# A change to a kernel

A Trainium2 kernel in Tile for eight cores. Each change is traced through the code before it is run; then its result is given, and at the end why.

## The inputs

From the reference program:

~~~python
D_MODEL = 2048
BATCH = 1
SEQ = 1024
DEPTH = 1
DEC_BATCH = 1
DEC_SEQ = 512
PAST_LEN = 128
N_META = 16
MIX_WIDTH = D_MODEL
F_GROUPS = 4
F_GROUP_DIM = 128
F_WIDTH = F_GROUPS * F_GROUP_DIM
MLA_HEADS = 8
Q_LORA = 768
KV_LORA = 512
QK_NOPE = 128
QK_ROPE = 64
V_HEAD = 128
MLA_WIDTH = MLA_HEADS * V_HEAD
ROPE_THETA = 10000.0
DIFF_HEADS = 4
DIFF_QK = 64
DIFF_V = 2 * DIFF_QK
DIFF_WIDTH = DIFF_HEADS * DIFF_V
REL_BUCKETS = 32
REL_MAX_DIST = 128
Q_BLOCK = 128
NORM_EPS = 1e-6
IN_SIZES = [F_WIDTH, Q_LORA, KV_LORA, QK_ROPE,
            DIFF_HEADS * 2 * DIFF_QK, DIFF_HEADS * 2 * DIFF_QK, DIFF_WIDTH, MIX_WIDTH]
IN_WIDTH = sum(IN_SIZES)
IN_SPLITS = [int(v) for v in np.cumsum(IN_SIZES[:-1])]
kernel_name = 'hybrid_fnet_mla_diffattn_encoder'
_drawn_inputs = setup_float32
def setup_float32(seed: int = 0) -> dict:
    key = jax.random.key(0)
    ks = jax.random.split(key, 20)
    nrm = jax.random.normal
    f32 = jnp.float32
    return {
        'x_prompt': nrm(ks[0], (BATCH, SEQ, D_MODEL), f32),
        'x_sample': nrm(ks[1], (DEC_BATCH, DEC_SEQ, D_MODEL), f32),
        'meta_tokens': nrm(ks[2], (N_META, D_MODEL), f32),
        'rel_bias': 0.1 * nrm(ks[3], (REL_BUCKETS, DIFF_HEADS), f32),
        'final_norm': 1.0 + 0.01 * nrm(ks[4], (D_MODEL,), f32),
        'norm_w': 1.0 + 0.01 * nrm(ks[5], (DEPTH, D_MODEL), f32),
        'w_in': nrm(ks[6], (DEPTH, D_MODEL, IN_WIDTH), f32) * D_MODEL ** -0.5,
        'w_fmix': nrm(ks[7], (DEPTH, F_GROUPS, F_GROUP_DIM, F_GROUP_DIM), f32) * F_GROUP_DIM ** -0.5,
        'q_norm': 1.0 + 0.01 * nrm(ks[8], (DEPTH, Q_LORA), f32),
        'w_uq': nrm(ks[9], (DEPTH, Q_LORA, MLA_HEADS * (QK_NOPE + QK_ROPE)), f32) * Q_LORA ** -0.5,
        'kv_norm': 1.0 + 0.01 * nrm(ks[10], (DEPTH, KV_LORA), f32),
        'w_ukv': nrm(ks[11], (DEPTH, KV_LORA, MLA_HEADS * (QK_NOPE + V_HEAD)), f32) * KV_LORA ** -0.5,
        'lam_q1': 0.1 * nrm(ks[12], (DEPTH, DIFF_QK), f32),
        'lam_k1': 0.1 * nrm(ks[13], (DEPTH, DIFF_QK), f32),
        'lam_q2': 0.1 * nrm(ks[14], (DEPTH, DIFF_QK), f32),
        'lam_k2': 0.1 * nrm(ks[15], (DEPTH, DIFF_QK), f32),
        'diff_norm': 1.0 + 0.01 * nrm(ks[16], (DEPTH, DIFF_V), f32),
        'w_o': nrm(ks[17], (DEPTH, MIX_WIDTH, D_MODEL), f32) * MIX_WIDTH ** -0.5,
    }
def setup_float32(seed=0):
    import zlib
    import numpy as np
    out = dict(_drawn_inputs(seed))
    spreads = {}
    factors = {'rel_bias': 12.562,
     'final_norm': 187.014,
     'norm_w': 8.0,
     'q_norm': 28.314,
     'kv_norm': 30.299,
     'lam_q1': 3.529,
     'lam_q2': 200.0,
     'diff_norm': 200.0}
    for name, (base, spread) in spreads.items():
        noise = np.random.default_rng([zlib.crc32(name.encode()), seed]).standard_normal(out[name].shape)
        drawn = base * np.exp(spread * noise) if base else spread * noise
        out[name] = __import__('jax').numpy.asarray(drawn.astype(out[name].dtype))
    for name, factor in factors.items():
        out[name] = (out[name] * factor).astype(out[name].dtype)
    return out
def setup_inputs():
    return {k: jnp.asarray(v).astype(jnp.bfloat16) for k, v in setup_float32(0).items()}
~~~

## The kernel

This version passes the check below. Parts that the changes do not touch are left out, as marked.

~~~python
import numpy as np
import concourse.bass as bass
import concourse.tile as tile
from concourse import mybir
BF = mybir.dt.bfloat16
F16 = mybir.dt.float16
F32 = mybir.dt.float32
I32 = mybir.dt.int32
ACT = mybir.ActivationFunctionType
OP = mybir.AluOpType
AX = mybir.AxisListType
GROUPS = [list(range(8))]
C8 = ("core_a", "core_b", "hbm")
NP_, NS_ = 1040, 528
OFF = 1100
FLEN = 2304
QSCALE = 1.0 / np.sqrt(192.0)
def input_shard_spec():
    return {
        "x_prompt": (None, C8, None),
        "x_sample": (None, C8, None),
        "w_uq": (None, None, C8),
        "w_ukv": (None, None, C8),
        "rel_bias": (None, ("core_a", "core_b")),
        "w_fmix": (None, ("core_a", "core_b"), None, None),
    }
def _bucket(rel):
    n = np.abs(rel)
    large = 8 + sum((n >= t).astype(np.int64) for t in (12, 16, 23, 32, 46, 64, 91))
    return (rel > 0) * 16 + np.where(n < 8, n, large)
def _rope(pos):
    inv = np.float32(10000.0) ** (-np.arange(0, 64, 2, dtype=np.float32) / np.float32(64))
    ang = (pos.astype(np.float32)[:, None] * inv[None, :]).astype(np.float32)
    c, s = np.cos(ang).T, np.sin(ang).T
    return np.concatenate([c, c, -s, s], 0)
def _seq_table(n, nt, tiles):
    t = np.arange(1, nt + 1)
    pos = np.concatenate([np.arange(16, n), np.arange(16)])
    ang = 2 * np.pi * ((pos[:, None] * t[None, :]) % n) / n
    sc = 0.5 / np.sqrt(n)
    out = np.zeros((2, tiles * 128, nt), np.float32)
    out[0, :n] = np.cos(ang) * sc
    out[1, :n] = -np.sin(ang) * sc
    return out.reshape(2 * tiles, 128, nt).astype(np.float16)
# ... lines 45 to 77 left out
def kernel(tc, ins, outs):
    nc = tc.nc
    V, S, PE, G = nc.vector, nc.scalar, nc.tensor, nc.gpsimd
    pid = nc.sync.partition_id()
    par = pid % 2
    C = {n: nc.inline_tensor(a, name="c_" + n) for n, a in _consts().items()}
    w_in = ins["w_in"][0].rearrange("(k p) c -> p k c", p=128)
    frow = nc.dram_tensor("frow_scratch", [1, FLEN], F16)
    with tc.sbuf_pool(name="sb", bufs=1) as sb, tc.psum_pool(name="ps", bufs=2) as ps, tc.manual_schedule():
        cur = {}
        def at(base):
            cur["o"] = base
        def T(name, shape, dt, bufs=1, tag=None, offset=None):
            size = int(np.prod(shape[1:])) * {BF: 2, F16: 2, F32: 4, I32: 4}[dt]
            size = (size + 31) // 32 * 32
            o = cur["o"] if offset is None else offset
            t = sb.tile(shape, dt, name=name, offset=o, bufs=bufs, **({"tag": tag} if tag else {}))
            if offset is None:
                cur["o"] = o + size * bufs
            return t
        def pS(dt=F32):
            return ps.tile([128, 1024], F32, name="pS", tag="S")
        flip = [0]
        def pXT(tag, dt=F32):
            return ps.tile([128, 512 if dt == F32 else 1024], dt, name="p" + tag + str(dt)[-3:], tag=tag, bufs=1)
        def pT(dt=F32):
            flip[0] ^= 1
            return pXT("XT"[flip[0]], dt)
        def pA(dt=F32):
            return ps.tile([128, 512 if dt == F32 else 1024], dt, name="pA" + str(dt)[-3:], tag="A")
        def dep(ins, on):
            tc.add_manual_dep(ins.ins, on.ins.name, mybir.DependencyInfo(mybir.DependencyClass.Sync, mybir.DependencyReason.DATA))
# ... lines 110 to 112 left out
        callP = T("callP", [128, 8, 11, 128], F16)
        rcvfg = T("rcvfg", [128, 8, 3, 2, 64], BF)
        NJ = [64, 64, 32, 32]
        rcvmd = [T(f"rcvmd{i}", [128, 8, 2, 64], BF) for i in range(2)]
        rcvd = T("rcvd", [128, 8, 64], BF)
        rcvm = [T(f"rcvm{i}", [128, 8, 32], BF) for i in range(2)]
        WOWN = cur["o"]
        wv = T("wv", [128, 16, 130], BF)
        wqk = T("wqk", [128, 16, 128], BF)
# ... lines 122 to 124 left out
        RA = cur["o"]
        PERS = RA + 65536
# ... lines 127 to 130 left out
        identb = T("identb", [128, 128], BF)
        onesb = T("onesb", [128, 128], BF)
# ... lines 133 to 138 left out
        gD = T("gD", [128, 1], F32)
# ... lines 140 to 149 left out
        krS = T("krS", [128, 8, 64], F16)
        krP = T("krP", [128, 8, 128], F16)
        fgsrc = T("fgsrc", [128, 8, 3, 2, 64], BF)
        TBP = T("TBP", [128, 1872], BF)
        TBS0 = cur["o"]
        TBS = T("TBS", [128, 912], BF)
        NSM = 32
# ... lines 157 to 159 left out
        def sm():
            nsm[0] += 1
            return sb.tile([128, 4], F32, name=f"sm{nsm[0]}", tag="small", bufs=NSM, offset=cur_small)
# ... lines 163 to 168 left out
        CSQ = cur["o"]
# ... lines 170 to 173 left out
        NWC = 6
        WCOFF = cur["o"]
# ... lines 176 to 186 left out
        HP = T("HP", [128, 1872], F16, offset=ohoff)
        HS = T("HS", [128, 912], F16, offset=ohoff + 3744)
# ... lines 189 to 195 left out
        SY = nc.sync
        def load_wc(k):
            t = sb.tile([128, 1408], BF, name=f"wc{k}", tag="wc", bufs=NWC, offset=WCOFF)
            d = nc.sync.dma_start(out=t[:, 0:1344], in_=w_in[:, k, 512:1856])
            wc.append(t)
            return d
# ... lines 202 to 208 left out
        G.memset(mh[:], -0.5)
        def rsqrt(v, y, sc, eps):
            G.tensor_scalar(y, v, sc, eps, OP.mult, OP.add)
            G.tensor_tensor(y, y, mh[:, 0:1].to_broadcast(list(y.shape)), OP.pow)
            return y
# ... lines 214 to 224 left out
        for x, np_, lo, dg in ((xa, 80, 0, diag[0]), (xb, 128, 80, diag[1])):
# ... lines 226 to 238 left out
        def kcopy(k, E_):
            E_.tensor_copy(wc[k][:, 1344:1376], wc[k][:, 1312:1344])
            E_.tensor_copy(wc[k][:, 1376:1408], wc[k][:, 1280:1312])
# ... lines 242 to 252 left out
        cc = b1.__enter__()
        def gather(cc, i, out, in_, pat="R p k f -> S p R k f"):
            inc = cc.remote_dma_broadcast_einops(out, in_, remote_sem=cc.sems[i], repeat=pat)
            tr = cc.last_trigger
            cc.wait_inc(cc.sems[i], inc, acquire=[out])
            return tr
        def a2a(cc, i, out, in_, pat):
            inc = cc.remote_dma_broadcast_einops(out, in_, remote_sem=cc.sems[i], rearrange=pat)
            cc.wait_inc(cc.sems[i], inc, acquire=[out])
        def gather2(i, out, lo):
            tr, inc = [], 0
            for z in range(2):
                ks = slice(z * 8, z * 8 + 8)
                inc += cc.remote_dma_broadcast_einops(out[:, :, ks, :], hown[:, ks, lo:lo + 64], remote_sem=cc.sems[i], repeat="R p k f -> S p R k f")
                tr.append(cc.last_trigger)
            cc.wait_inc(cc.sems[i], inc, acquire=[out])
            return tr[0]
        gather2(0, hall[0][:], 0)
# ... lines 271 to 296 left out
        def bias1():
            for n in range(5):
                w = min(512, FLEN - n * 512)
                p = pA()
                PE.matmul(p[0:1, 0:w], rb[:], oh[:, n * 512:n * 512 + w], start=True, stop=True)
                S.copy(oh[0:1, n * 512:n * 512 + w], p[0:1, 0:w])
            nc.sync.dma_start(out=frow[:], in_=oh[0:1, :])
            for tl, wd, w0, st in ((HP, 1872, 848, 128), (HS, 912, 400, 64)):
                for hf in range(2):
                    nc.sync.dma_start(out=tl[hf * 64:(hf + 1) * 64, :], in_=bass.AP(frt, OFF - w0 - 63 - st * hf, [[1, 64], [1, wd]]))
        def table(dst, src, rv, a, b, copy):
            p = pS()
            for n in range(a, b, 512):
                w = min(512, b - n)
                PE.matmul(p[:, n - a:n - a + w], rv[:], src[:, n:n + w], start=True, stop=True)
            copy(dst[:, a:b], p[:, 0:b - a])
# ... lines 313 to 317 left out
        def cslot(j):
            b = banks[j // 2]
            return b[:, (j % 2) * 208:(j % 2) * 208 + 208]
        def cstep(k):
            if k >= 4:
                kcopy(k, G)
            for j in range(11):
                PE.matmul(cslot(j), wc[k][:, j * 128:(j + 1) * 128], hown[:, k, :],
                          start=(k == 0 and j % 2 == 0), stop=(k == 15), skip_group_check=True)
        th_off = RA
        nat = lambda c: slice(None) if c == 0 else slice((c - 1) * 64, c * 64)
        def gate(p, out, views):
            t = sb.tile([128, 512], F32, name="th_", tag="th", bufs=2, offset=th_off)
            S.activation(t[:], p[:, :], ACT.Tanh, scale=0.5)
            for o_, i_ in views:
                V.scalar_tensor_tensor(o_(out), i_(t[:]), 1.0, i_(p[:, :]), OP.add, OP.mult)
        def col(w, c):
            p = pA()
            for k in range(16):
                PE.matmul(p[:, :], w[:, k, :], hall[c][:, :, k, :], start=(k == 0), stop=(k == 15))
            return p
        def r8(a):
            return a.rearrange("p (r j) -> p r j", r=8)
        def qviews(c):
            if c < 2:
                return [(lambda a: a, lambda a: a)]
            return [(lambda a, h=h: a[:, h * 256:(h + 1) * 256].rearrange("p (r j) -> p r j", r=8),
                     lambda a, h=h: a.rearrange("p (r j) -> p r j", r=8)[:, :, h * 32:(h + 1) * 32]) for h in range(2)]
        def col_qk(c, p=None):
            p = p or col(wqk, c)
            for o_, i_ in qviews(c):
                S.activation(o_(qk[c][:]), i_(p[:, :]), ACT.Copy, scale=0.125)
            kd = kdS if c == 0 else kdP
            V.tensor_copy(r8(kd[0:64, 16:])[:, :, nat(c)], r8(p[64:128, :]))
# ... lines 352 to 357 left out
        def fold_u():
            V.scalar_tensor_tensor(wuF[:, :, 1:64], wu[:, :, 127:64:-1], coef[:, 2:3], wu[:, :, 1:64], OP.mult, OP.add)
            V.tensor_copy(wuF[:, :, 0:1], wu[:, :, 0:1])
        def r4(a):
            return a.rearrange("p (r j) -> p r j", r=4)
        def col_u(c):
            p = pA()
            for k in range(16):
                for h in range(2):
                    PE.matmul(p[h * 64:(h + 1) * 64, 0:256], wuF[:, k, 0:64], hall[c][:, 4 * h:4 * h + 4, k, :], start=(k == 0), stop=(k == 15))
            S.copy(r4((uS if c == 0 else uP)[:])[:, :, nat(c)], r4(p[:, 0:256]))
        def col_gm(c):
            gate(col(wgm, c), gm[c][:], qviews(c))
        def col_gfd(c):
            gate(col(wgfd, c), fgsrc[:, :, c, 1, :], [(lambda a: a, r8)])
# ... lines 373 to 414 left out
        for lo, hi, dst in ((0, 64, cS), (80, 208, cP), (64, 80, cM)):
# ... lines 416 to 464 left out
        col_gfd(2)
        def vd_tiles(dst, slot, lts):
            p = pT()
            for t, (a0, r0, a1, r1) in enumerate(lts):
                for k in range(16):
                    PE.matmul(p[0:64, t * 129:(t + 1) * 129], a0[:, r0, k, :], wv[:, k, 0:129], start=(k == 0), stop=(k == 15))
                    PE.matmul(p[64:128, t * 129:(t + 1) * 129], a1[:, r1, k, :], wv[:, k, 0:129], start=(k == 0), stop=(k == 15))
            pv = p[:, 0:258].rearrange("p (a b) -> p a b", a=2)
            S.copy(dst, pv[:, :, 0:128])
            V.tensor_copy(u64[:, slot:slot + 2].unsqueeze(2), pv[:, :, 128:129])
        def vd_P(n):
            vd_tiles(vdP[:, 2 * n:2 * n + 2, :], 4 + 2 * n, [(hall[1], t, hall[2], t) for t in (2 * n, 2 * n + 1)])
# ... lines 477 to 481 left out
        sgn = coef[:, 2:3]
        def outer(dst, np_, slot, n):
            G.tensor_tensor(dst, u64[0:np_, slot:slot + n].unsqueeze(2).to_broadcast([np_, n, 128]), a64b[0:np_, :].unsqueeze(1).to_broadcast([np_, n, 128]), OP.mult)
        def fx(a):
# ... lines 486 to 504 left out
        def seq_S():
            p = pT()
            for t in range(5):
                PE.matmul(p[:, 0:264], xfS[:, t, :] if t < 4 else xfM[:], tabS[:, t, :], start=(t == 0), stop=(t == 4))
            S.copy(yfP[:, 0:249], p[:, 15:264])
            V.tensor_scalar(yfP[:, 249:512], p[:, 262::-1], sgn, None, OP.mult)
            G.tensor_copy(fgsrc[:, :, 0, 0, :], r8(yfP[:, 0:512]))
        def seq_P():
            p = pS()
            for t in range(9):
                lt = xfP[:, t, :] if t < 8 else xfM[:]
                PE.matmul(p[:, 0:512], lt, tabP[:, t, 0:512], start=(t == 0), stop=(t == 8))
                PE.matmul(p[:, 512:520], lt, tabP[:, t, 512:520], start=(t == 0), stop=(t == 8))
            S.copy(yfQ[:, 0:505], p[:, 15:520])
            V.tensor_scalar(yfQ[:, 505:1024], p[:, 518::-1], sgn, None, OP.mult)
            G.tensor_copy(fgsrc[:, :, 1:3, 0, :], yfQ[:].rearrange("p (r c j) -> p r c j", r=8, c=2))
            a2a(cc, 5, rcvfg[:].rearrange("p r c k j -> p r (c k j)"), fgsrc[:].rearrange("p r c k j -> p r (c k j)"), "R p S f -> S p R f")
# ... lines 522 to 528 left out
        def load_wo(z):
            w_ = T("wo_a" if z == 0 else "wo_b", [128, 8, 2048], BF, offset=RA + 32768 * z)
            for k in range(0, 8, 2):
                nc.sync.dma_start(out=w_[:, k:k + 2, :], in_=wo_d[:, 8 * z + k:8 * z + k + 2, :])
            wo.append(w_)
        wo = []
        def vd_S(h):
            vd_tiles(vdS[:, 2 * h:2 * h + 2, :], 2 * h, [(hall[0], 2 * t, hall[0], 2 * t + 1) for t in (2 * h, 2 * h + 1)])
# ... lines 537 to 543 left out
        HH = T("HH", [128, 1584], F16, offset=ohoff)
        rev4 = T("rev4", [128, 128], F16, offset=ohoff + 3200)
        nc.sync.dma_start(out=rev4[:], in_=C["rev4"][:])
        for r in range(4):
            nc.sync.dma_start(out=HH[r * 32:(r + 1) * 32, :], in_=bass.AP(frt, OFF - 624 - 31 - 128 * r, [[1, 32], [1, 1584]]))
        at(0)
        qn = [T(f"qn{c}", [128, 512], F16) for c in range(3)]
        qr = [T(f"qr{c}", [128, 512], F16) for c in range(3)]
        knS = T("knS", [128, 512], F16)
        vS = T("vS", [128, 4, 128], F16)
        knM = T("knM", [128, 16], F16)
        vM = T("vM", [128, 128], F16)
        knP = T("knP", [128, 1024], F16)
        vP = T("vP", [128, 8, 128], F16)
        TBH = T("TBH", [128, 1584], BF)
        assert cur["o"] <= 16384
        G.memset(vM[:], 0.0)
        def meta_kv():
            p = pA()
            for k in range(4):
                PE.matmul(p[:, 0:16], wkvF[:, k, 0:128], cM[:, 6 + k, :], start=(k == 0), stop=(k == 3))
            S.copy(knM[:], p[:, 0:16])
            p = pA()
            for k in range(4):
                PE.matmul(p[0:16, 0:128], cM[:, 6 + k, :], wkvF[:, k, 128:256], start=(k == 0), stop=(k == 3))
            S.copy(vM[0:16, :], p[0:16, 0:128])
# ... lines 570 to 586 left out
        def kS_up():
            p = pT()
            for k in range(4):
                PE.matmul(p[:, :], wkvF[:, k, 0:128], callS[:, :, 6 + k, :], start=(k == 0), stop=(k == 3))
            V.tensor_copy(knS[:], p[:, :])
            G.tensor_copy(krS[:], callS[:, :, 10, :])
        def vS_up():
            p = pT()
            for t in range(4):
                for k in range(4):
                    for e in range(2):
                        PE.matmul(p[e * 64:(e + 1) * 64, t * 128:(t + 1) * 128], callS[:, 2 * t + e, 6 + k, :], wkvF[:, k, 128:256], start=(k == 0), stop=(k == 3))
            V.tensor_copy(vS[:].rearrange("p a b -> p (a b)"), p[:, :])
        def kP_up(n):
            p = pT()
            for k in range(4):
                PE.matmul(p[:, :], wkvF[:, k, 0:128], callP[:, 4 * n:4 * n + 4, 6 + k, :], start=(k == 0), stop=(k == 3))
            S.copy(knP[:, n * 512:(n + 1) * 512], p[:, :])
        def vP_up(h):
            p = pT()
            for t in range(4):
                for k in range(4):
                    PE.matmul(p[:, t * 128:(t + 1) * 128], callP[:, 4 * h + t, 6 + k, :], wkvF[:, k, 128:256], start=(k == 0), stop=(k == 3))
            V.tensor_copy(vP[:, 4 * h:4 * h + 4, :].rearrange("p a b -> p (a b)"), p[:, :])
        def pb_zero():
            for b in Pb:
                G.memset(b[:, 1040:1152], 0.0)
        def krP_up():
            G.tensor_copy(krP[:], callP[:, :, 10, :])
# ... lines 616 to 622 left out
        at(49152)
        PBS0 = cur["o"]
        PbS = [T(f"PbS{i}", [128, 640], F16) for i in range(3)]
        SMO = cur["o"]
        at(SMO + 2560)
        mdsrc = [T(f"mdsrc{i}", [128, 8, 2, NJ[i]], BF) for i in range(2)]
        assert cur["o"] <= 60416
        at(60416)
        dsrc = T("dsrc", [128, 8, 64], BF)
        msrc = [T(f"msrc{i}", [128, 8, 32], BF) for i in range(2)]
        ZT0 = cur["o"]
        zt = T("zt", [128, 1024], F32)
        og = T("og", [128, 1024], BF)
        XRES0 = cur["o"]
        xres = T("xres", [128, 1024], BF)
        gfn = T("gfn", [128, 1024], BF)
        YK0 = cur["o"]
        at(YK0 + 512)
        DSUM0 = cur["o"]
        at(DSUM0 + 512)
        dsq = T("dsq", [128, 4, 64], BF)
        dg = T("dg", [128, 256], F16)
        dva = T("dva", [128, 4], F32)
        dvb = T("dvb", [128, 4], F32)
        DS2 = cur["o"]
        LATE = DS2 + 1024
# ... lines 649 to 654 left out
        ogall = [T(f"ogall{i}", [128, 8, 1024], BF) for i in range(2)]
# ... lines 656 to 659 left out
        def wb(ch, i):
            return 400 - 128 * i if ch == 0 else 848 - 256 * i if ch == 1 else 624 - 64 - 32 * (ch - 2) - 512 * i
        TBs = [TBS, TBP, TBH, TBH]
        def qsl(ch, i):
            o = 256 * (ch - 2) if ch >= 2 else 0
            return min(ch, 2), slice(o + i * 128, o + (i + 1) * 128)
        MO = [0, 512, 1024, 1280]
        def attend_meta(ch):
            SEQ = ch == 0
            kd, TB = (kdS if SEQ else kdP), TBs[ch]
            ni = NJ[ch] // 16
            pm = pT()
            for i in range(ni):
                c, qs = qsl(ch, i)
                PE.matmul(pm[:, i * 16:(i + 1) * 16], qn[c][:, qs], knM[:], start=True, stop=False)
                PE.matmul(pm[:, i * 16:(i + 1) * 16], qr[c][:, qs], cM[:, 10, :], start=False, stop=True)
            for i in range(ni):
                c, qs = qsl(ch, i)
                PE.matmul(pm[:, 64 + i * 16:64 + (i + 1) * 16], qk[c][:, qs], kd[:, 0:16], start=True, stop=True)
            smm = sb.tile([128, ni, 16], F32, name=f"smm{ch}", offset=SMO + MO[ch])
            smd = sb.tile([128, ni, 16], F32, name=f"smd{ch}", offset=SMO + MO[ch] + 64 * ni)
            V.tensor_copy(smm[:].rearrange("p a b -> p (a b)"), pm[:, 0:16 * ni])
            for i in range(ni):
                V.tensor_tensor(smd[:, i, :], pm[:, 64 + i * 16:64 + (i + 1) * 16], TB[:, wb(ch, i) - 16:wb(ch, i)], OP.add)
            mm = T(f"mm{ch}", [128, ni], F32, offset=SMO + 2304 + 64 * ch)
            md = T(f"md{ch}", [128, ni], F32, offset=SMO + 2336 + 64 * ch)
            V.tensor_reduce(mm[:], smm[:], AX.X, OP.max)
            V.tensor_reduce(md[:], smd[:], AX.X, OP.max)
            meta[ch] = ((smm, mm), (smd, md))
        class Unit:
            pass
        units = []
        order = [(ch, i, kind) for ch in range(2) for i in range(4) for kind in range(2)]
        order += [(ch, i, kind) for kind in (1, 0) for ch in (2, 3) for i in range(2)]
        nk = [0, 0]
        for ch, i, kind in order:
            u = Unit()
            u.ch, u.i, u.kind, u.n = ch, i, kind, len(units)
# ... lines 698 to 703 left out
        def st_scores(u):
# ... lines 705 to 709 left out
            P_ = u.P = (PbS if u.SEQ else Pb)[u.n % 3]
# ... lines 711 to 719 left out
            else:
# ... lines 721 to 724 left out
                TB = TBs[ch]
# ... lines 726 to 730 left out
        def st_exp(u):
            nx, ls, nm = u.nx, u.ls, u.nm
            if u.kind == 1:
                S.activation(u.P[:, 0:nx + 16], u.src, ACT.Exp, bias=nm[:, 0:1], accum_out=ls[:, 2:3])
            else:
                S.activation(u.P[:, 0:nx], u.src, ACT.Exp, bias=nm[:, 0:1], accum_out=ls[:, 0:1])
                S.activation(u.P[:, nx:nx + 16], u.smet[:, u.i, :], ACT.Exp, bias=nm[:, 0:1], accum_out=ls[:, 1:2])
        held = [False]
        def st_trA(u):
            PT = u.PT = PTt[u.n % 2]
            n1 = min(5, u.nt + 1)
            pt = pXT("T", F16)
            for t in range(n1):
                PE.transpose(pt[:, t * 128:(t + 1) * 128], u.P[:, t * 128:(t + 1) * 128], ident[:])
            V.tensor_copy(PT[:, 0:n1, :].rearrange("p a b -> p (a b)"), pt[:, 0:n1 * 128])
            u.rl = rl = sm()
            if u.kind == 0:
                V.tensor_scalar(u.ls[:, 2:3], u.ls[:, 0:1], u.ls[:, 1:2], 2.0, OP.add, OP.mult)
            V.reciprocal(rl[:, 0:1], u.ls[:, 2:3])
        def st_trB(u):
            if u.nt + 1 > 5:
                pt = pA(F16)
                for t in range(5, 9):
                    PE.transpose(pt[:, (t - 5) * 128:(t - 4) * 128], u.P[:, t * 128:(t + 1) * 128], ident[:])
                S.copy(u.PT[:, 5:9, :].rearrange("p a b -> p (a b)"), pt[:, 0:512])
        def st_av(u):
            po = pA()
            if u.kind == 0:
                vx, vm = (vS if u.SEQ else vP), vM
            else:
                vx, vm = (vdS if u.SEQ else vdP), vdM
            for t in range(u.nt + 1):
                PE.matmul(po[:, 0:128], u.PT[:, t, :], vx[:, t, :] if t < u.nt else vm[:], start=(t == 0), stop=(t == u.nt))
            u.osb = osb = sb.tile([128, 128], BF, name=f"osb{u.kind}", tag="osb", bufs=3, offset=SMO + 1536)
            S.activation(osb[:], po[:, 0:128], ACT.Copy, scale=u.rl[:, 0:1])
        def st_out(u):
            pt2 = pA(BF)
            PE.transpose(pt2[:, 0:128], u.osb[:], identb[:])
            rr = 128 // NJ[u.ch]
            rs_ = slice(rr * u.i, rr * (u.i + 1))
            if u.ch < 2:
                dst = mdsrc[u.ch][:, rs_, u.kind, :]
            elif u.kind == 0:
                dst = msrc[u.ch - 2][:, rs_, :]
            else:
                dst = dsrc[:, rs_, 32 * (u.ch - 2):32 * (u.ch - 1)]
            pv = pt2[:, 0:128].rearrange("p (r j) -> p r j", r=rr)
            c, qs = qsl(u.ch, u.i)
            if u.kind == 0:
                u.last = V.tensor_tensor(dst, pv, gm[c][:, qs].rearrange("p (r j) -> p r j", r=rr), OP.mult)
            else:
                u.last = S.activation(dst, pv, ACT.Copy, scale=lamt[:, 3:4])
        eps_d = 1e-5
        pj = {}
        at(LATE)
        ykf = T("ykf", [128, 3, 4, 64], BF)
        gfn4 = T("gfn4", [128, 512], BF)
        pair4 = T("pair4", [128, 128], F32)
        assert cur["o"] <= 82944
        xr = [xres, T("xr1", [128, 1024], BF, offset=PBS0), T("xr2", [128, 512], BF, offset=PBS0 + 2048), T("xr3", [128, 512], BF, offset=XRES0)]
        ogs = [og, og, T("og2", [128, 512], BF, offset=TBS0), T("og3", [128, 512], BF, offset=XRES0 + 1024)]
        zts = [zt, zt, T("zt2", [128, 512], F32, offset=ZT0), T("zt3", [128, 512], F32, offset=ZT0 + 2048)]
        def load_gf():
            for hf in range(2):
                nc.sync.dma_start(out=gfn[hf * 64:(hf + 1) * 64, :], in_=bass.AP(fnap.tensor, hf * 1024, [[0, 64], [1, 1024]]))
            for g in range(4):
                nc.sync.dma_start(out=gfn4[g * 32:(g + 1) * 32, :], in_=bass.AP(fnap.tensor, g * 512, [[0, 32], [1, 512]]))
            nc.sync.dma_start(out=pair4[:], in_=C["pair4"][:])
        def load_x(ch):
            nj = NJ[ch]
            w = 16 * nj
            src = ins["x_sample"][0] if ch == 0 else ins["x_prompt"][0, 0:64] if ch == 1 else ins["x_prompt"][0, 32 * ch:32 * ch + 32]
            for g in range(128 // nj):
                nc.sync.dma_start(out=xr[ch][g * nj:(g + 1) * nj, :], in_=src[:, g * w:(g + 1) * w])
        def pj_fnet(ch):
            dsum = T(f"dsum{ch}", [128, 4, 64], F32, offset=DS2)
            G.tensor_tensor(dsum[:], rcvfg[:, 0::2, ch, 0, :], rcvfg[:, 1::2, ch, 0, :], OP.add)
            G.tensor_tensor(ykf[0:64, ch, :, :], dsum[0:64], rcvfg[0:64, 0::2, ch, 1, :], OP.mult)
            G.tensor_tensor(ykf[64:128, ch, :, :], dsum[64:128], rcvfg[64:128, 1::2, ch, 1, :], OP.mult)
        def dview(c):
            return rcvd[:, :, :] if c == 2 else rcvmd[c][:, :, 1, :]
        def pj_prep(c):
            rm = dview(c)
            ds2 = pj[c, "d"] = sb.tile([128, 4, 64], F32, name=f"ds2_{c}", offset=DS2)
            steps.append(lambda: V.tensor_tensor(ds2[:], rm[:, 0::2, :], rm[:, 1::2, :], OP.add))
            steps.append(lambda: V.tensor_tensor(dsq[:], ds2[:], ds2[:], OP.mult))
        def pj_norm(c):
            pq = pA()
            df = dsq[:].rearrange("p a b -> p (a b)")
            for g in range(2):
                PE.matmul(pq[:, g:g + 1], df[:, g * 128:(g + 1) * 128], onesb[:, 0:1], start=True, stop=True)
            V.tensor_copy(dva[:, 0:2], pq[:, 0:2])
            y = rsqrt(dva[:, 0:2], dvb[:, 0:2], 1.0 / 128, 1e-5)
            for g in range(2):
                steps.append(lambda g=g: V.tensor_scalar(dg[:, g * 128:(g + 1) * 128], ident[:], y[:, g:g + 1], None, OP.mult))
        def pj_norm2(c):
            pr = pA()
            PE.matmul(pr[:, 0:256], onesb[:], dg[:], start=True, stop=True)
            ds2 = pj[c, "d"]
            d2 = ds2[:].rearrange("p a b -> p (a b)")
            ykd = pj[c, "yk"] = T(f"ykd{c}", [128, 4, 64], BF, offset=YK0)
            g = rcvfg[:, :, c, 1, :]
            steps.append(lambda: V.scalar_tensor_tensor(d2, d2, gD[:, 0:1], pr[:, 0:256], OP.mult, OP.mult))
            steps.append(lambda: V.tensor_tensor(ykd[0:64], ds2[0:64], g[0:64, 1::2, :], OP.mult))
            steps.append(lambda: V.tensor_tensor(ykd[64:128], ds2[64:128], g[64:128, 0::2, :], OP.mult))
        steps = []
        def step(n=1):
            for _ in range(n):
                if steps:
                    steps.pop(0)()
        def pj_mm(ch, half, ks, last=False):
            nj = NJ[ch]
            w = 16 * nj
            first = (ch, half) not in pj
            if first:
                pj[ch, half] = pXT("X")
                held[0] = True
            p = pj[ch, half]
            hs = slice(32 * (ch - 2), 32 * (ch - 1)) if ch >= 2 else slice(0, 64)
            c = min(ch, 2)
            for i, k in enumerate(ks):
                if k < 4:
                    lt = ykf[:, c, k, hs]
                elif k < 12:
                    lt = rcvmd[ch][:, k - 4, 0, :] if ch < 2 else rcvm[ch - 2][:, k - 4, :]
                else:
                    lt = pj[c, "yk"][:, k - 12, hs]
                wt = wo[k // 8][:, k % 8, :]
                for g in range(128 // nj):
                    PE.matmul(p[g * nj:(g + 1) * nj, :], lt, wt[:, g * w + half * 512:g * w + (half + 1) * 512],
                              start=(first and i == 0), stop=(last and i == len(ks) - 1), **({"tile_position": (0, g * nj)} if nj == 32 else {}))
        def pj_zt(ch, half=0):
            p = pj[ch, half]
            held[0] = False
            if half == 0:
                pj[ch, "ss"] = T(f"ss{ch}", [128, 4], F32, offset=DSUM0 + 32 * ch)
            ss = pj[ch, "ss"]
            sl = slice(half * 512, (half + 1) * 512)
            V.tensor_tensor(zts[ch][:, sl], p[:, :], xr[ch][:, sl], OP.add)
            S.activation(ogs[ch][:, sl], zts[ch][:, sl], ACT.Square, accum_out=ss[:, half:half + 1])
        def pj_fin(ch):
            ss = pj[ch, "ss"]
            v1, a1, a2 = (T(f"fin{ch}{x}", [128, 4], F32, offset=DSUM0 + 128 + 96 * ch + 32 * x) for x in range(3))
            pq = pA()
            m = NJ[ch] // 32
            PE.matmul(pq[:, 0:m], (pairM if ch < 2 else pair4)[:], ss[:, 0:m], start=True, stop=True)
            S.copy(v1[:, 2:2 + m], pq[:, 0:m])
            if m == 2:
                G.tensor_tensor(v1[:, 2:3], v1[:, 2:3], v1[:, 3:4], OP.add)
            rz = rsqrt(v1[:, 2:3], a1[:, 0:1], 1.0 / 2048, 1e-6)
            pj[ch, "rz"] = rz
        def pj_og(ch):
            V.scalar_tensor_tensor(ogs[ch][:], zts[ch][:], pj[ch, "rz"], (gfn if ch < 2 else gfn4)[:], OP.mult, OP.mult)
        def pj_send(ch, sem):
            gather(cc, sem, ogall[ch][:], ogs[ch][:], "R p f -> S p R f")
        def pj_store(ch, after=None):
            nj = NJ[ch]
            w = 16 * nj
            for g in range(128 // nj):
                src = ogall[ch][g * nj:(g + 1) * nj, :, :]
                if ch == 0:
                    dst = outs[1][0].rearrange("(r j) d -> j r d", r=8)
                elif ch == 1:
                    dst = outs[0][0].rearrange("(r c j) d -> c j r d", r=8, c=2)[0]
                else:
                    dst = outs[0][0].rearrange("(r c j) d -> c j r d", r=8, c=4)[ch]
                d = nc.sync.dma_start(out=dst[:, :, g * w:(g + 1) * w], in_=src)
                if after is not None:
                    dep(d, after)
        MDP = "R p S k f -> S p R k f"
        b2 = None
        N = len(units)
        plan = {}
        def enter_b2():
            nonlocal b2, cc
            b1.__exit__(None, None, None)
            b2 = tc.collective(replica_groups=GROUPS, shared_outs=[r[:] for r in rcvmd + [rcvd] + rcvm] + [ogall[0][:], ogall[1][:]], sems=7)
            cc = b2.__enter__()
        def at_iter(n, f, *a):
            plan.setdefault(n, []).append(lambda: f(*a))
        early = {}
        def filler(n, f, *a):
            early.setdefault(n, []).append(lambda: f(*a))
# ... lines 914 to 939 left out
        for ch in range(3):
# ... lines 941 to 943 left out
        at_iter(13, pj_mm, 0, 0, range(4, 12))
        at_iter(14, pj_norm2, 0)
        at_iter(14, pj_mm, 0, 0, range(0, 4))
        at_iter(16, pj_mm, 0, 0, range(12, 16), True)
        at_iter(16, pj_zt, 0, 0)
        at_iter(17, pj_mm, 0, 1, range(0, 8))
        at_iter(18, pj_mm, 0, 1, range(8, 16), True)
        at_iter(18, pj_zt, 0, 1)
        at_iter(19, load_x, 3)
        at_iter(19, pj_fin, 0)
        at_iter(19, pj_prep, 1)
        at_iter(20, pj_og, 0)
        at_iter(20, pj_send, 0, 5)
        at_iter(20, pj_norm, 1)
        at_iter(20, pj_mm, 1, 0, range(4, 12))
        at_iter(21, pj_norm2, 1)
        at_iter(21, pj_mm, 1, 0, range(0, 4))
        at_iter(22, pj_mm, 1, 0, range(12, 16), True)
        at_iter(22, pj_zt, 1, 0)
        at_iter(23, pj_mm, 1, 1, range(0, 8))
        at_iter(24, pj_prep, 2)
        at_iter(24, pj_mm, 1, 1, range(8, 16), True)
        at_iter(24, pj_zt, 1, 1)
        at_iter(25, pj_norm, 2)
        at_iter(25, pj_mm, 2, 0, range(0, 4))
        at_iter(25, pj_fin, 1)
        at_iter(26, pj_norm2, 2)
        at_iter(26, pj_og, 1)
        at_iter(26, pj_send, 1, 6)
        sends = {7: (0, rcvmd[0], mdsrc[0]), 15: (1, rcvmd[1], mdsrc[1]), 19: (2, rcvd, dsrc), 21: (3, rcvm[0], msrc[0]), 23: (4, rcvm[1], msrc[1])}
        attend_meta(0)
        for n in range(N + 3):
            if n < N:
# ... lines 977 to 991 left out
            if 0 <= n - 3 < N:
                u = units[n - 3]
                st_out(u)
                if u.n in sends:
                    i, r_, m_ = sends[u.n]
                    a2a(cc, i, r_[:], m_[:], MDP if i < 2 else "R p S f -> S p R f")
                    if u.n == 19:
                        pj_store(0, u.last)
            if n >= N:
                step(3)
                for f in plan.get(n, []):
                    f()
        pj_store(1, units[-1].last)
        step(20)
        pj_mm(2, 0, range(4, 12))
        pj_mm(2, 0, range(12, 16), True)
        pj_zt(2)
        pj_mm(3, 0, range(0, 4))
        pj_mm(3, 0, range(12, 16))
        pj_fin(2)
        b2.__exit__(None, None, None)
        pj_og(2)
        pj_mm(3, 0, range(4, 12), True)
        ogall += [T(f"ogall{i}", [128, 8, 512], BF, offset=16384 + 8192 * (i - 2)) for i in (2, 3)]
        with tc.collective(replica_groups=GROUPS, shared_outs=[ogall[2][:], ogall[3][:]], sems=2) as c4:
            cc = c4
            pj_send(2, 0)
            pj_store(2)
            pj_zt(3)
            pj_fin(3)
            pj_og(3)
            pj_send(3, 1)
            pj_store(3)
~~~

## The check

Each version is built for the chip and then run in the instruction-level simulator with its race detector on. The run must end, and the outputs must be finite and agree with the reference within bounds. A version can fail by a data race, a semaphore race, a deadlock, NaN or inf, wrong values, a read of memory that it has not written, or a refusal by the build. The simulator fills memory that was never written with NaN and refuses most reads of bytes that still belong to an earlier tile. Tile gives a tile its slot at its first write; tiles of one tag take their slots in the order in which the code first writes them, while other ready work may be reordered; a deadlock over slots is found when the kernel is built.

## Change 1, to the kernel above

~~~diff
--- before.py
+++ after.py
@@ -113,9 +113,9 @@
         callP = T("callP", [128, 8, 11, 128], F16)
         rcvfg = T("rcvfg", [128, 8, 3, 2, 64], BF)
         NJ = [64, 64, 32, 32]
-        rcvmd = [T(f"rcvmd{i}", [128, 8, 2, 64], BF) for i in range(2)]
-        rcvd = T("rcvd", [128, 8, 64], BF)
-        rcvm = [T(f"rcvm{i}", [128, 8, 32], BF) for i in range(2)]
+        rcvmd = [T(f"rcvmd{i}", [128, 8, 2, NJ[i]], BF) for i in range(3)]
+        rcvd3 = T("rcvd3", [128, 8, 32], BF)
+        rcvm3 = T("rcvm3", [128, 8, 32], BF)
         WOWN = cur["o"]
         wv = T("wv", [128, 16, 130], BF)
         wqk = T("wqk", [128, 16, 128], BF)
@@ -150,6 +150,7 @@
         krS = T("krS", [128, 8, 64], F16)
         krP = T("krP", [128, 8, 128], F16)
         fgsrc = T("fgsrc", [128, 8, 3, 2, 64], BF)
+        TBP0 = cur["o"]
         TBP = T("TBP", [128, 1872], BF)
         TBS0 = cur["o"]
         TBS = T("TBS", [128, 912], BF)
@@ -547,10 +548,11 @@
         for r in range(4):
             nc.sync.dma_start(out=HH[r * 32:(r + 1) * 32, :], in_=bass.AP(frt, OFF - 624 - 31 - 128 * r, [[1, 32], [1, 1584]]))
         at(0)
-        qn = [T(f"qn{c}", [128, 512], F16) for c in range(3)]
-        qr = [T(f"qr{c}", [128, 512], F16) for c in range(3)]
+        qn, qr = [T("qn0", [128, 512], F16)], [T("qr0", [128, 512], F16)]
         knS = T("knS", [128, 512], F16)
         vS = T("vS", [128, 4, 128], F16)
+        qn += [T(f"qn{c}", [128, 512], F16) for c in (1, 2)]
+        qr += [T(f"qr{c}", [128, 512], F16) for c in (1, 2)]
         knM = T("knM", [128, 16], F16)
         vM = T("vM", [128, 128], F16)
         knP = T("knP", [128, 1024], F16)
@@ -623,13 +625,15 @@
         at(49152)
         PBS0 = cur["o"]
         PbS = [T(f"PbS{i}", [128, 640], F16) for i in range(3)]
-        SMO = cur["o"]
+        SMO = PBS0 + 4096
         at(SMO + 2560)
+        MDS0 = cur["o"]
         mdsrc = [T(f"mdsrc{i}", [128, 8, 2, NJ[i]], BF) for i in range(2)]
         assert cur["o"] <= 60416
         at(60416)
-        dsrc = T("dsrc", [128, 8, 64], BF)
-        msrc = [T(f"msrc{i}", [128, 8, 32], BF) for i in range(2)]
+        mdsrc += [T("mdsrc2", [128, 8, 2, 32], BF)]
+        dsrc3 = T("dsrc3", [128, 8, 32], BF)
+        msrc3 = T("msrc3", [128, 8, 32], BF)
         ZT0 = cur["o"]
         zt = T("zt", [128, 1024], F32)
         og = T("og", [128, 1024], BF)
@@ -640,7 +644,7 @@
         at(YK0 + 512)
         DSUM0 = cur["o"]
         at(DSUM0 + 512)
-        dsq = T("dsq", [128, 4, 64], BF)
+        dsq = T("dsq", [128, 256], BF)
         dg = T("dg", [128, 256], F16)
         dva = T("dva", [128, 4], F32)
         dvb = T("dvb", [128, 4], F32)
@@ -690,7 +694,7 @@
             pass
         units = []
         order = [(ch, i, kind) for ch in range(2) for i in range(4) for kind in range(2)]
-        order += [(ch, i, kind) for kind in (1, 0) for ch in (2, 3) for i in range(2)]
+        order += [(ch, i, kind) for ch in (2, 3) for kind in (1, 0) for i in range(2)]
         nk = [0, 0]
         for ch, i, kind in order:
             u = Unit()
@@ -735,7 +739,6 @@
             else:
                 S.activation(u.P[:, 0:nx], u.src, ACT.Exp, bias=nm[:, 0:1], accum_out=ls[:, 0:1])
                 S.activation(u.P[:, nx:nx + 16], u.smet[:, u.i, :], ACT.Exp, bias=nm[:, 0:1], accum_out=ls[:, 1:2])
-        held = [False]
         def st_trA(u):
             PT = u.PT = PTt[u.n % 2]
             n1 = min(5, u.nt + 1)
@@ -768,12 +771,10 @@
             PE.transpose(pt2[:, 0:128], u.osb[:], identb[:])
             rr = 128 // NJ[u.ch]
             rs_ = slice(rr * u.i, rr * (u.i + 1))
-            if u.ch < 2:
+            if u.ch < 3:
                 dst = mdsrc[u.ch][:, rs_, u.kind, :]
-            elif u.kind == 0:
-                dst = msrc[u.ch - 2][:, rs_, :]
             else:
-                dst = dsrc[:, rs_, 32 * (u.ch - 2):32 * (u.ch - 1)]
+                dst = (msrc3 if u.kind == 0 else dsrc3)[:, rs_, :]
             pv = pt2[:, 0:128].rearrange("p (r j) -> p r j", r=rr)
             c, qs = qsl(u.ch, u.i)
             if u.kind == 0:
@@ -786,10 +787,9 @@
         ykf = T("ykf", [128, 3, 4, 64], BF)
         gfn4 = T("gfn4", [128, 512], BF)
         pair4 = T("pair4", [128, 128], F32)
-        assert cur["o"] <= 82944
-        xr = [xres, T("xr1", [128, 1024], BF, offset=PBS0), T("xr2", [128, 512], BF, offset=PBS0 + 2048), T("xr3", [128, 512], BF, offset=XRES0)]
-        ogs = [og, og, T("og2", [128, 512], BF, offset=TBS0), T("og3", [128, 512], BF, offset=XRES0 + 1024)]
-        zts = [zt, zt, T("zt2", [128, 512], F32, offset=ZT0), T("zt3", [128, 512], F32, offset=ZT0 + 2048)]
+        xr = [xres, T("xr1", [128, 1024], BF), T("xr2", [128, 512], BF), T("xr3", [128, 512], BF, offset=XRES0)]
+        ogs = [og, og, T("og2", [128, 512], BF, offset=TBP0 + 4096), T("og3", [128, 512], BF, offset=XRES0 + 1024)]
+        assert cur["o"] <= 82944, cur["o"]
         def load_gf():
             for hf in range(2):
                 nc.sync.dma_start(out=gfn[hf * 64:(hf + 1) * 64, :], in_=bass.AP(fnap.tensor, hf * 1024, [[0, 64], [1, 1024]]))
@@ -808,29 +808,30 @@
             G.tensor_tensor(ykf[0:64, ch, :, :], dsum[0:64], rcvfg[0:64, 0::2, ch, 1, :], OP.mult)
             G.tensor_tensor(ykf[64:128, ch, :, :], dsum[64:128], rcvfg[64:128, 1::2, ch, 1, :], OP.mult)
         def dview(c):
-            return rcvd[:, :, :] if c == 2 else rcvmd[c][:, :, 1, :]
+            return rcvd3[:, :, :] if c == 3 else rcvmd[c][:, :, 1, :]
         def pj_prep(c):
-            rm = dview(c)
-            ds2 = pj[c, "d"] = sb.tile([128, 4, 64], F32, name=f"ds2_{c}", offset=DS2)
+            rm, nj = dview(c), NJ[c]
+            ds2 = pj[c, "d"] = sb.tile([128, 4, nj], F32, name=f"ds2_{c}", offset=DS2 + (512 if c == 3 else 0))
             steps.append(lambda: V.tensor_tensor(ds2[:], rm[:, 0::2, :], rm[:, 1::2, :], OP.add))
-            steps.append(lambda: V.tensor_tensor(dsq[:], ds2[:], ds2[:], OP.mult))
+            steps.append(lambda: V.tensor_tensor(dsq[:, 0:4 * nj], ds2[:].rearrange("p a b -> p (a b)"), ds2[:].rearrange("p a b -> p (a b)"), OP.mult))
         def pj_norm(c):
-            pq = pA()
-            df = dsq[:].rearrange("p a b -> p (a b)")
-            for g in range(2):
-                PE.matmul(pq[:, g:g + 1], df[:, g * 128:(g + 1) * 128], onesb[:, 0:1], start=True, stop=True)
-            V.tensor_copy(dva[:, 0:2], pq[:, 0:2])
-            y = rsqrt(dva[:, 0:2], dvb[:, 0:2], 1.0 / 128, 1e-5)
-            for g in range(2):
+            pq = pXT("T")
+            m = NJ[c] // 32
+            for g in range(m):
+                PE.matmul(pq[:, g:g + 1], dsq[:, g * 128:(g + 1) * 128], onesb[:, 0:1], start=True, stop=True)
+            V.tensor_copy(dva[:, 0:m], pq[:, 0:m])
+            y = rsqrt(dva[:, 0:m], dvb[:, 0:m], 1.0 / 128, 1e-5)
+            for g in range(m):
                 steps.append(lambda g=g: V.tensor_scalar(dg[:, g * 128:(g + 1) * 128], ident[:], y[:, g:g + 1], None, OP.mult))
         def pj_norm2(c):
-            pr = pA()
-            PE.matmul(pr[:, 0:256], onesb[:], dg[:], start=True, stop=True)
+            pr = pXT("T")
+            nj = NJ[c]
+            PE.matmul(pr[:, 0:4 * nj], onesb[:], dg[:, 0:4 * nj], start=True, stop=True)
             ds2 = pj[c, "d"]
             d2 = ds2[:].rearrange("p a b -> p (a b)")
-            ykd = pj[c, "yk"] = T(f"ykd{c}", [128, 4, 64], BF, offset=YK0)
-            g = rcvfg[:, :, c, 1, :]
-            steps.append(lambda: V.scalar_tensor_tensor(d2, d2, gD[:, 0:1], pr[:, 0:256], OP.mult, OP.mult))
+            ykd = pj[c, "yk"] = T(f"ykd{c}", [128, 4, nj], BF, offset=YK0 + (256 if c == 3 else 0))
+            g = rcvfg[:, :, c, 1, :] if c < 2 else rcvfg[:, :, 2, 1, 32 * (c - 2):32 * (c - 1)]
+            V.scalar_tensor_tensor(d2, d2, gD[:, 0:1], pr[:, 0:4 * nj], OP.mult, OP.mult)
             steps.append(lambda: V.tensor_tensor(ykd[0:64], ds2[0:64], g[0:64, 1::2, :], OP.mult))
             steps.append(lambda: V.tensor_tensor(ykd[64:128], ds2[64:128], g[64:128, 0::2, :], OP.mult))
         steps = []
@@ -843,31 +844,35 @@
             w = 16 * nj
             first = (ch, half) not in pj
             if first:
-                pj[ch, half] = pXT("X")
-                held[0] = True
+                pj[ch, half] = pXT("T" if ch == 3 else "X")
             p = pj[ch, half]
             hs = slice(32 * (ch - 2), 32 * (ch - 1)) if ch >= 2 else slice(0, 64)
             c = min(ch, 2)
+            if first and ch >= 2:
+                PE.matmul(p[:, :], identb[:], xr[ch][:], start=True, stop=False)
+                first = False
             for i, k in enumerate(ks):
                 if k < 4:
                     lt = ykf[:, c, k, hs]
                 elif k < 12:
-                    lt = rcvmd[ch][:, k - 4, 0, :] if ch < 2 else rcvm[ch - 2][:, k - 4, :]
+                    lt = rcvmd[ch][:, k - 4, 0, :] if ch < 3 else rcvm3[:, k - 4, :]
                 else:
-                    lt = pj[c, "yk"][:, k - 12, hs]
+                    lt = pj[ch, "yk"][:, k - 12, :]
                 wt = wo[k // 8][:, k % 8, :]
                 for g in range(128 // nj):
                     PE.matmul(p[g * nj:(g + 1) * nj, :], lt, wt[:, g * w + half * 512:g * w + (half + 1) * 512],
                               start=(first and i == 0), stop=(last and i == len(ks) - 1), **({"tile_position": (0, g * nj)} if nj == 32 else {}))
         def pj_zt(ch, half=0):
             p = pj[ch, half]
-            held[0] = False
             if half == 0:
                 pj[ch, "ss"] = T(f"ss{ch}", [128, 4], F32, offset=DSUM0 + 32 * ch)
             ss = pj[ch, "ss"]
             sl = slice(half * 512, (half + 1) * 512)
-            V.tensor_tensor(zts[ch][:, sl], p[:, :], xr[ch][:, sl], OP.add)
-            S.activation(ogs[ch][:, sl], zts[ch][:, sl], ACT.Square, accum_out=ss[:, half:half + 1])
+            src = p[:, :]
+            if ch < 2:
+                src = zt[:, sl]
+                V.tensor_tensor(src, p[:, :], xr[ch][:, sl], OP.add)
+            S.activation(ogs[ch][:, sl], src, ACT.Square, accum_out=ss[:, half:half + 1])
         def pj_fin(ch):
             ss = pj[ch, "ss"]
             v1, a1, a2 = (T(f"fin{ch}{x}", [128, 4], F32, offset=DSUM0 + 128 + 96 * ch + 32 * x) for x in range(3))
@@ -879,22 +884,32 @@
                 G.tensor_tensor(v1[:, 2:3], v1[:, 2:3], v1[:, 3:4], OP.add)
             rz = rsqrt(v1[:, 2:3], a1[:, 0:1], 1.0 / 2048, 1e-6)
             pj[ch, "rz"] = rz
-        def pj_og(ch):
-            V.scalar_tensor_tensor(ogs[ch][:], zts[ch][:], pj[ch, "rz"], (gfn if ch < 2 else gfn4)[:], OP.mult, OP.mult)
-        def pj_send(ch, sem):
-            gather(cc, sem, ogall[ch][:], ogs[ch][:], "R p f -> S p R f")
-        def pj_store(ch, after=None):
+        def pj_og(ch, z=None):
+            if z is None:
+                V.scalar_tensor_tensor(ogs[ch][:], zt[:], pj[ch, "rz"], gfn[:], OP.mult, OP.mult)
+                return
+            sl = slice(z * 256, (z + 1) * 256)
+            V.scalar_tensor_tensor(ogs[ch][:, sl], pj[ch, 0][:, sl], pj[ch, "rz"], gfn4[:, sl], OP.mult, OP.mult)
+        def pj_send(ch, sem, z=None):
+            if z is None:
+                gather(cc, sem, ogall[ch][:], ogs[ch][:], "R p f -> S p R f")
+            else:
+                gather(cc, sem, ogall[ch][z][:], ogs[ch][:, z * 256:(z + 1) * 256], "R p f -> S p R f")
+        def pj_store(ch, after=None, z=None):
             nj = NJ[ch]
             w = 16 * nj
             for g in range(128 // nj):
-                src = ogall[ch][g * nj:(g + 1) * nj, :, :]
+                gs = slice(g * nj, (g + 1) * nj)
                 if ch == 0:
                     dst = outs[1][0].rearrange("(r j) d -> j r d", r=8)
                 elif ch == 1:
                     dst = outs[0][0].rearrange("(r c j) d -> c j r d", r=8, c=2)[0]
                 else:
                     dst = outs[0][0].rearrange("(r c j) d -> c j r d", r=8, c=4)[ch]
-                d = nc.sync.dma_start(out=dst[:, :, g * w:(g + 1) * w], in_=src)
+                if z is None:
+                    d = nc.sync.dma_start(out=dst[:, :, g * w:(g + 1) * w], in_=ogall[ch][gs, :, :])
+                else:
+                    d = nc.sync.dma_start(out=dst[:, :, g * w + z * 256:g * w + (z + 1) * 256], in_=ogall[ch][z][gs, :, :])
                 if after is not None:
                     dep(d, after)
         MDP = "R p S k f -> S p R k f"
@@ -904,7 +919,14 @@
         def enter_b2():
             nonlocal b2, cc
             b1.__exit__(None, None, None)
-            b2 = tc.collective(replica_groups=GROUPS, shared_outs=[r[:] for r in rcvmd + [rcvd] + rcvm] + [ogall[0][:], ogall[1][:]], sems=7)
+            b2 = tc.collective(replica_groups=GROUPS, shared_outs=[rcvmd[0][:], rcvmd[1][:], ogall[0][:]], sems=3)
+            cc = b2.__enter__()
+        def enter_b3():
+            nonlocal b2, cc
+            b2.__exit__(None, None, None)
+            for ch, offs in ((2, (0, PBS0)), (3, (MDS0, TBP0))):
+                ogall.append([T(f"ogall{ch}{z}", [128, 8, 256], BF, offset=offs[z]) for z in range(2)])
+            b2 = tc.collective(replica_groups=GROUPS, shared_outs=[rcvmd[2][:], rcvd3[:], rcvm3[:], ogall[1][:]] + [ogall[ch][z][:] for ch in (2, 3) for z in range(2)], sems=8)
             cc = b2.__enter__()
         def at_iter(n, f, *a):
             plan.setdefault(n, []).append(lambda: f(*a))
@@ -944,33 +966,35 @@
         at_iter(13, pj_mm, 0, 0, range(4, 12))
         at_iter(14, pj_norm2, 0)
         at_iter(14, pj_mm, 0, 0, range(0, 4))
-        at_iter(16, pj_mm, 0, 0, range(12, 16), True)
-        at_iter(16, pj_zt, 0, 0)
-        at_iter(17, pj_mm, 0, 1, range(0, 8))
-        at_iter(18, pj_mm, 0, 1, range(8, 16), True)
-        at_iter(18, pj_zt, 0, 1)
-        at_iter(19, load_x, 3)
-        at_iter(19, pj_fin, 0)
+        at_iter(15, pj_mm, 0, 0, range(12, 16), True)
+        at_iter(15, pj_zt, 0, 0)
+        at_iter(16, pj_mm, 0, 1, range(0, 8))
+        at_iter(17, pj_mm, 0, 1, range(8, 16), True)
+        at_iter(17, pj_zt, 0, 1)
+        at_iter(18, load_x, 3)
+        at_iter(18, pj_fin, 0)
+        at_iter(19, pj_og, 0)
+        at_iter(19, pj_send, 0, 2)
         at_iter(19, pj_prep, 1)
-        at_iter(20, pj_og, 0)
-        at_iter(20, pj_send, 0, 5)
         at_iter(20, pj_norm, 1)
         at_iter(20, pj_mm, 1, 0, range(4, 12))
+        at_iter(21, enter_b3)
         at_iter(21, pj_norm2, 1)
         at_iter(21, pj_mm, 1, 0, range(0, 4))
         at_iter(22, pj_mm, 1, 0, range(12, 16), True)
         at_iter(22, pj_zt, 1, 0)
-        at_iter(23, pj_mm, 1, 1, range(0, 8))
+        at_iter(23, pj_mm, 1, 1, range(0, 16), True)
+        at_iter(23, pj_zt, 1, 1)
         at_iter(24, pj_prep, 2)
-        at_iter(24, pj_mm, 1, 1, range(8, 16), True)
-        at_iter(24, pj_zt, 1, 1)
+        at_iter(24, pj_mm, 2, 0, range(0, 4))
+        at_iter(24, pj_fin, 1)
         at_iter(25, pj_norm, 2)
-        at_iter(25, pj_mm, 2, 0, range(0, 4))
-        at_iter(25, pj_fin, 1)
+        at_iter(25, pj_og, 1)
+        at_iter(25, pj_send, 1, 3)
+        at_iter(25, pj_mm, 2, 0, range(4, 12))
         at_iter(26, pj_norm2, 2)
-        at_iter(26, pj_og, 1)
-        at_iter(26, pj_send, 1, 6)
-        sends = {7: (0, rcvmd[0], mdsrc[0]), 15: (1, rcvmd[1], mdsrc[1]), 19: (2, rcvd, dsrc), 21: (3, rcvm[0], msrc[0]), 23: (4, rcvm[1], msrc[1])}
+        at_iter(26, pj_prep, 3)
+        sends = {7: (0, rcvmd[0], mdsrc[0]), 15: (1, rcvmd[1], mdsrc[1]), 19: (0, rcvmd[2], mdsrc[2]), 21: (1, rcvd3, dsrc3), 23: (2, rcvm3, msrc3)}
         attend_meta(0)
         for n in range(N + 3):
             if n < N:
@@ -994,31 +1018,35 @@
                 st_out(u)
                 if u.n in sends:
                     i, r_, m_ = sends[u.n]
-                    a2a(cc, i, r_[:], m_[:], MDP if i < 2 else "R p S f -> S p R f")
+                    a2a(cc, i, r_[:], m_[:], MDP if u.n < 20 else "R p S f -> S p R f")
                     if u.n == 19:
                         pj_store(0, u.last)
             if n >= N:
                 step(3)
                 for f in plan.get(n, []):
                     f()
-        pj_store(1, units[-1].last)
         step(20)
-        pj_mm(2, 0, range(4, 12))
         pj_mm(2, 0, range(12, 16), True)
         pj_zt(2)
+        pj_store(1, units[-1].last)
+        pj_norm(3)
+        step(20)
         pj_mm(3, 0, range(0, 4))
+        pj_fin(2)
+        for z in range(2):
+            pj_og(2, z)
+            pj_send(2, 4 + z, z)
+        pj_norm2(3)
+        step(20)
+        for z in range(2):
+            pj_store(2, None, z)
         pj_mm(3, 0, range(12, 16))
-        pj_fin(2)
+        pj_mm(3, 0, range(4, 12), True)
+        pj_zt(3)
+        pj_fin(3)
+        for z in range(2):
+            pj_og(3, z)
+            pj_send(3, 6 + z, z)
+        for z in range(2):
+            pj_store(3, None, z)
         b2.__exit__(None, None, None)
-        pj_og(2)
-        pj_mm(3, 0, range(4, 12), True)
-        ogall += [T(f"ogall{i}", [128, 8, 512], BF, offset=16384 + 8192 * (i - 2)) for i in (2, 3)]
-        with tc.collective(replica_groups=GROUPS, shared_outs=[ogall[2][:], ogall[3][:]], sems=2) as c4:
-            cc = c4
-            pj_send(2, 0)
-            pj_store(2)
-            pj_zt(3)
-            pj_fin(3)
-            pj_og(3)
-            pj_send(3, 1)
-            pj_store(3)
~~~

### Trace

1. Hunks in order.
 - Receive tiles: `rcvmd` becomes three tiles sized by `NJ[i]`; `rcvd3`, `rcvm3` are new.
 - `TBP0` is recorded.
 - `qn0, qr0, knS, vS` are placed first at offset 0.
 - `SMO = PBS0 + 4096`, `MDS0` is recorded; `mdsrc2`, `dsrc3`, `msrc3` replace `dsrc`, `msrc`.
 - `dsq` becomes [128, 256].
 - Chunk 2 is ordered before chunk 3. `held` is removed.
 - `xr1`, `xr2` move, `og2` moves, `zt2`, `zt3` go.
 - `pj_prep`, `pj_norm`, `pj_norm2` handle chunk 3 separately, and both norms take tag "T".
 - `pj_mm` puts chunk 3 in tag "T" and seeds chunks 2 and 3 with `identb` times `xr`.
 - `pj_zt` and `pj_og` read PSUM directly for these chunks; send and store split into `z` halves.
 - `enter_b3` is new, with 8 semaphores; the plan and the tail are reordered.

2. Space in the low region. `qn0`, `qr0`, `knS`, `vS` take 1024 bytes each, so 0..4096, exactly `ogall20` (8*256*2 = 4096). `PbS` is 3*1280 = 3840 from 49152; `SMO` is 53248, `MDS0` is 55808. `mdsrc0` and `mdsrc1` take 2048 each, ending at 59904, under 60416. `ogall21` covers 49152..53248 and `ogall30` covers 55808..59904. No overlap with `SMO`.

3. Space above 60416. The three source tiles take 1024+512+512, so `ZT0` = 62464. `zt` ends 66560, `og` 68608, `xres` 70656, `gfn` 72704 = `YK0`, `DSUM0` 73216, `dsq` starts 73728 and ends 74240, `dg` 74752, `dva`/`dvb` 74816 = `DS2`, `LATE` 75840. Then `ykf` 77376, `gfn4` 78400, `pair4` 78912, `xr1` 80960, `xr2` 81984. The assert at 82944 holds.

4. `TBP` is 3744 and `TBS` 1824 bytes, 5568 together. `ogall31` takes the first 4096, `og2` the next 1024, to 5120. Does anything still read those tables at n = 21? `TBs` gives `TBH` to chunks 2 and 3; chunk 1 ends with unit 15, whose output stage is n = 18. Likewise `qn0`, `knS` and `PbS` serve units 0 to 7 only, and `mdsrc1` is sent at n = 18 inside the block that `enter_b3` leaves. The overlays have finished readers.

5. Semaphores. N = 24 and n runs to 26. The first block uses 0 (n = 10), 1 (n = 18), 2 (n = 19), with `sems=3`. The plan enters the next block at n = 21; sends of units 19, 21, 23 fall at n = 22, 24, 26 on 0, 1, 2; `pj_send(1, 3)` at 25; the tail uses 4, 5, 6, 7. Eight indices, each used once. The `a2a` pattern test `u.n < 20` gives the four-index form to units 7, 15, 19, whose tiles have four dimensions. Consistent.

6. Norm shapes. For chunk 3, `ds2` is [128, 4, 32], 512 bytes at `DS2+512`, ending exactly at `LATE`. `m` = 1; `dsq[:, 0:128]` yields one column, `dg[:, 0:128]` one diagonal, `pr[:, 0:128]` matches `d2`. `ykd2` and `ykd3` are 256 bytes each at `YK0` and `YK0+256`. The gate slice `32*(c-2):32*(c-1)` selects the right half. Chunk 2: `pj_prep` at 24, two steps drained at 25 before `pj_norm`; one diagonal step drained at 26 before `pj_norm2`. Every producer precedes its consumer.

7. Is the seed legal? `identb` and `xr` are both BF, the output is 512 fp32 columns, one bank. The Trainium skill's PSUM page says a `first_mm` write sets the bits of the columns in all written quadrants; the seed covers four quadrants, so later `start=False` matmuls at 32-partition positions add. Whether the group check accepts a full-height start followed by 32-row pieces without `skip_group_check` is not shown by the lines. `pj_og` on Vector reads one PSUM tensor plus `gfn4` in SBUF, within that page's one-PSUM-input limit.

8. PSUM tags. S takes two tiles of two banks, A two banks, X and T one bank each: 8. `pXT` passes `bufs=1`. Chunk 2 takes "X" at n = 24, after `pj_zt(1, 1)` at 23 reads the last of chunk 1. Its last reader is now `pj_og(2, z)`, and the tail asks for no other "X" tile. That tag is free of conflict in the printed tail.

9. Tag "T" in the main loop: `st_trA` takes it and copies it out at once; `pj_norm` and `pj_norm2` for chunks 0 to 2 each take it and read it out with an immediate `V.tensor_copy` or `V.scalar_tensor_tensor`. At those calls no accumulator of chunk 3 exists yet. These close.

10. Tag "T" in the tail, in code order:
 - `pj_norm(3)`: `pq = pXT("T")`, written by one matmul, read into `dva`. It can be released.
 - `pj_mm(3, 0, range(0, 4))`: `first` is true, `pj[3, 0] = pXT("T" if ch == 3 else "X")`; the seed is its first write and takes the only slot. 16 further matmuls follow.
 - `pj_norm2(3)`: `pr = pXT("T")`, then `PE.matmul(pr[:, 0:4 * nj], ...)` is the first write of a second "T" tile.
 - `pj_mm(3, 0, range(12, 16))` and `range(4, 12)` write `pj[3, 0]` again; `pj_zt(3)` and `pj_og(3, z)` read it.

11. Can `pr` obtain a slot? The tag has one buffer, and `pj[3, 0]` is released only after its last accessor, `pj_og(3, 1)`. That accessor needs the `range(12, 16)` matmuls, whose `lt` is `pj[3, "yk"]`. `ykd3` is written from `ds2`, which `V.scalar_tensor_tensor(d2, d2, gD[:, 0:1], pr[:, 0:4 * nj], ...)` updates out of `pr`. So `pr` waits on the release of `pj[3, 0]`, the release on matmuls reading `ykd3`, and `ykd3` on `pr`. The tag's slot goes in the code order of first writes and the rest of the cycle is in data, so reordering other ready work cannot break it. The different widths used do not help: both are the [128, 512] F32 tile of the same tag.

12. Could the old form have had this? There `pj_norm2` used `pA()`, with two buffers, and chunk 3's accumulator sat in "X". The new tag choices create the collision, and removing the hold marker adds no protection.

13. Weighing. The layout, semaphore indices and norm shapes close. The group check on the seed is open but has no line against it. The second "T" tile between two parts of chunk 3's accumulation is certain on every schedule, and such a slot deadlock is met when the kernel is built. The forecast is a deadlock on the one-buffer PSUM tag "T", at `pj_norm2(3)`.

Verdict before the run: it deadlocks (chance of passing: 3 in 100).

### Result

The version deadlocked.

~~~text
concourse.bass_interp.DeadlockException: Deadlock detected!
Tile pTt32_3069 (needed by I-3070, InstMatmult from kernel.py::829) is waiting for a slot of tag 'T' of pool 'ps' (bufs=1); all of that tag's slots are held by pTt32_3037.
If the tiles on a line above must be live at the same time, raise bufs= for their tag or give some of them another tag.
Core 0, ins I-3072, InstTensorScalarPtr from kernel.py::834 deadlocked waiting for instruction I-3070, InstMatmult from kernel.py::829 to complete in instruction I-3072
Core 0, ins I-3073, InstTensorTensor from kernel.py::835 deadlocked waiting for instruction I-3072, InstTensorScalarPtr from kernel.py::834 to complete in instruction I-3073
Core 0, ins I-3074, InstTensorTensor from kernel.py::836 deadlocked waiting for instruction I-3072, InstTensorScalarPtr from kernel.py::834 to complete in instruction I-3074
Core 0, ins I-3074, InstTensorTensor from kernel.py::836 deadlocked waiting for instruction I-3073, InstTensorTensor from kernel.py::835 to start in instruction I-3074
Core 0, ins I-3083, InstMatmult from kernel.py::863 deadlocked waiting for instruction I-3074, InstTensorTensor from kernel.py::836 to complete in instruction I-3083
Core 0, ins I-3083, InstMatmult from kernel.py::863 deadlocked waiting for instruction I-3073, InstTensorTensor from kernel.py::835 to complete in instruction I-3083
Core 0, ins I-3083, InstMatmult from kernel.py::863 deadlocked waiting for instruction I-3070, InstMatmult from kernel.py::829 to start in instruction I-3083
Core 0, ins I-3084, InstMatmult from kernel.py::863 deadlocked waiting for instruction I-3074, InstTensorTensor from kernel.py::836 to complete in instruction I-3084
Core 0, ins I-3084, InstMatmult from kernel.py::863 deadlocked waiting for instruction I-3073, InstTensorTensor from kernel.py::835 to complete in instruction I-3084
Core 0, ins I-3084, InstMatmult from kernels/kernel
~~~

## Trying a fix

Steps 10 and 11 found this fault: `pTt32_3069` is `pr` in `pj_norm2(3)`, and the holder `pTt32_3037` is `pj[3, 0]`. I-3070 is the norm matmul; the stuck I-3083 reads `ykd3`. Chunk 3's `pr` needs tag "A", whose two buffers no long accumulator holds.

~~~diff
--- before.py
+++ after.py
@@ -825,5 +825,5 @@
                 steps.append(lambda g=g: V.tensor_scalar(dg[:, g * 128:(g + 1) * 128], ident[:], y[:, g:g + 1], None, OP.mult))
         def pj_norm2(c):
-            pr = pXT("T")
+            pr = pA() if c == 3 else pXT("T")
             nj = NJ[c]
             PE.matmul(pr[:, 0:4 * nj], onesb[:], dg[:, 0:4 * nj], start=True, stop=True)
~~~

In the printed tail, tag "A" is used only by `pj_fin`, whose tile is copied out at once, so `pr` gets a slot while `pj[3, 0]` keeps "T". PSUM stays at 8 banks, and chunks 0 to 2 are unchanged. Open risks are the full-height seed followed by 32-row pieces under the group check, and the overlays of `enter_b3`, which the deadlock kept from being run. Both look sound in the printed lines, so a pass is likely. Chance of passing: 77 in 100.

The patched version passed the check.

The pass confirms that chunk 3's `pr` on tag "A" ends the wait and that the seed and the overlays of `enter_b3` hold in the check; the patched version was not run on a chip. The patch cures the fault and declares no dependency; `pr` now waits at most for an earlier tile of tag "A", and none of those needs `pr`. It gives up only chunk 3's `pr` on "T". Tag "A" was not the only place: by the printed lines, moving chunk 3's accumulator to tag "S" should also break the cycle.

## Why change 1 failed

The rule, as the message reports it, is that tag `T` has one slot (`bufs=1` in `pXT`) and a second tile waits until the first is released, which comes after its last use. In the earlier passing kernel `pj_norm2` used `pA()`, whose tag has two buffers, chunk 3 accumulated in `X`, and chunk 3 had no norm of its own.

On a chip. The build stops while the instructions are being ordered, so no program exists and nothing reaches a chip.

The trace in hindsight. The forecast was right. Steps 10 and 11 decided it. The byte sums (62464, 75840, 81984), the eight semaphore indices and the eight PSUM banks recount correctly. Step 6's drain for chunks 0 and 1 rests on left-out lines. Step 7's doubt about the full-height seed followed by 32-row matmuls is settled for the checker: the patched version keeps that seed and passes. The overlays of steps 2 to 4 also stand in that version.

To carry over. When a change moves a tile to another tag, list that tag's tiles in code order and count how many are live where each is first written. A tile that finds every buffer held only waits if the holders can finish without it; it deadlocks if the remaining uses of every holder depend on it, as when its result feeds the accumulation that holds a one-buffer tag.
